# A layer with two gated linear recurrences and a feed-forward block

A Trainium2 kernel in Tile, and a series of changes to it. Each change is traced through the code, then its result is given.

The kernel normalises four blocks of 512 tokens, projects them, runs two recurrences as interleaved generators (`rw_stream` and `hg_stream`), and follows with a feed-forward block whose products use high and low float32r parts. In `rw_super`, 64 triangular 32×32 blocks, one for each `e`, `q`, `u`, `b` and `h`, go from `M` through `Ed` in DRAM to `E`. Each block occupies two partitions of `E`, and each of the two solves for 16 of the 32 columns of the inverse in `Ti` by a 31-step forward substitution on VectorE. The inverse blocks are rearranged into `TZ` and transposed into `TTs` at rows `er0(e) + 32 * q`; the matmuls into `z` and `z2` then add the off-diagonal block. Semaphores and slot waits are generated from the tile accesses, and tiles of one tag in `rp` share a single slot unless `bufs` is given, as for `hX`.

## The inputs

The reference program's inputs, by name, type and shape:

~~~text
x: float32 [1, 2048, 1024]
norm1_w: float32 [1, 1024]
w_in: float32 [1, 1024, 3840]
hg_lb_logits: float32 [2, 512]
hg_norm_w: float32 [1, 512]
rw_shift_mu: float32 [1, 1792]
rw_w0: float32 [1, 512]
rw_w2: float32 [1, 64, 512]
rw_a0: float32 [1, 512]
rw_a2: float32 [1, 64, 512]
rw_g2: float32 [1, 128, 512]
rw_k_k: float32 [1, 512]
rw_k_a: float32 [1, 512]
rw_r_k: float32 [1, 512]
rw_ln_w: float32 [1, 512]
rw_ln_b: float32 [1, 512]
w_out: float32 [1, 1024, 1024]
norm2_w: float32 [1, 1024]
w_up: float32 [1, 1024, 5632]
conv_w: float32 [1, 3, 5632]
conv_b: float32 [1, 5632]
w_down: float32 [1, 2816, 1024]
final_norm_w: float32 [1024]
~~~

## The kernel

This version passes the check below. Parts that the changes do not touch are left out, as marked.

~~~python
from contextlib import ExitStack
import concourse.bass as bass
import concourse.tile as tile
from concourse import mybir
from concourse._compat import with_exitstack
F32 = mybir.dt.float32
F32R = mybir.dt.float32r
BF16 = mybir.dt.bfloat16
U32 = mybir.dt.uint32
AF = mybir.ActivationFunctionType
ALU = mybir.AluOpType
AX = mybir.AxisListType
PSUM = bass.MemoryType.PSUM
DRAM = bass.MemoryType.DRAM
NOSYNC = mybir.DependencyInfo(mybir.DependencyClass.NoSync, mybir.DependencyReason.DATA)
P = 128
T = 2048
D = 1024
KD = D // P
BLK = 512
NBLK = T // BLK
FF = 2816
NFF = FF // P
TICK = 2000.0
NEG_C = -0.6065306597126334
HG_SCALE = 128.0 ** -0.5
C_CEN, C_ONE, C_S1, C_DG = 0, 128, 256, 384
C_LV = 448
C_SCAN = C_LV + 6 * 64
C_ID = C_SCAN + 512
C_W = C_ID + 128
def make_consts():
    import numpy as np
    c = np.zeros((P, C_W), np.float32)
    p = np.arange(P)[:, None]
    q = np.arange(P)[None, :]
    same = ((p // 64) == (q // 64)).astype(np.float32)
    c[:, C_ID:C_ID + P] = p == q
    c[:, C_CEN:C_CEN + P] = (p == q) - same / 64.0
    c[:, C_ONE:C_ONE + P] = same
    t = np.arange(64)[None, :]
    s = p % 64
    c[:, C_S1:C_S1 + 64] = t > s
    c[:, C_S1 + 64:C_S1 + 128] = t >= s
    c[:, C_DG:C_DG + 64] = t == s
    for l in range(6):
        m = 1 << l
        tq = np.arange(64).reshape(-1, 2, m)[:, 1, :].reshape(1, 32)
        c[:, C_LV + 64 * l:C_LV + 64 * l + 32] = ((tq // (2 * m)) == (s // (2 * m))) & ((s // m) % 2 == 0)
    c[:, C_SCAN:C_SCAN + 512] = (np.arange(512) % 64 != 0)[None, :]
    return c
@with_exitstack
def tile_layer(ctx, tc, consts, x, norm1_w, w_in, hg_lb_logits, hg_norm_w, rw_shift_mu, rw_w0, rw_w2,
# ... lines 54 to 57 left out
    V, S, TE = nc.vector, nc.scalar, nc.tensor
    dma, store = nc.sync.dma_start, nc.gpsimd.dma_start
    cp = ctx.enter_context(tc.tile_pool(name="cp", bufs=1, reuse_waits="tile"))
    dp = ctx.enter_context(tc.tile_pool(name="dp", bufs=1, space=DRAM))
    pools = {}
    cx = ctx.enter_context(ExitStack())
    xp_ = cx.enter_context(tc.tile_pool(name="xp", bufs=1, reuse_waits="tile"))
    def row_tile():
        return xp_.tile([P, 4, D], F32, tag="xt", name="xt", bufs=1)
    ident = cp.tile([P, P], F32, name="ident")
    cst = cp.tile([P, C_ID], F32, name="cst")
    dma(ident, consts[:, C_ID:C_ID + P])
    first = row_tile()
    for i in range(4):
        dma(first[:, i, :], x[0, i * P:(i + 1) * P, :])
    cen = cst[:, C_CEN:C_CEN + P]
    blk1 = cst[:, C_ONE:C_ONE + P]
    s1m = cst[:, C_S1:C_S1 + P]
    dgm = cst[:, C_DG:C_DG + 64]
    scanm = cst[:, C_SCAN:C_SCAN + 512]
    ones = cp.tile([P, P], F32, name="ones")
    V.memset(ones, 1.0)
    def pst(name):
        return pools["ps"].tile([P, 512], F32, tag="mm", name=name, bufs=8)
    def eps_tile(v, name):
        t_ = cp.tile([P, 1], F32, name=name)
        V.memset(t_, v)
        return t_
# ... lines 86 to 90 left out
    def act(out_, in_, func, **kw):
        want = tables.get(func)
        if want is not None and want != tab["now"]:
            pre = S.preload_act_table_set(want)
            for u_ in tab["uses"]:
                tc.add_manual_dep(pre.ins, u_.ins.name, NOSYNC, reason="table order")
            tab.update(now=want, pre=pre, uses=[])
        i_ = S.activation(out_, in_, func, **kw)
        if want is not None:
            tc.add_manual_dep(i_.ins, tab["pre"].ins.name, NOSYNC, reason="table order")
            tab["uses"].append(i_)
        return i_
    def rstd(pool, xt, name, sqt="nsq", sqb=1):
        sq = pool.tile([P, D], BF16, tag=sqt, name="nsq", bufs=sqb)
        st = pool.tile([P, 2], F32, tag="nst", name=name, bufs=8)
# ... lines 106 to 109 left out
    vt = cp.tile([P, P], F32, name="vt")
    off = {}
    with tc.tile_pool(name="vp", bufs=1, reuse_waits="tile") as vp, tc.tile_pool(name="ps0", bufs=1, space=PSUM, reuse_waits="tile") as pools["ps"]:
        rows = vp.tile([P, P], F32, name="rows")
        V.memset(rows, 0.0)
        n = 0
        queues = [nc.gpsimd.dma_start, S.dma_start]
        for nm, a, k in (("n1", norm1_w, 8), ("n2", norm2_w, 8), ("hgn", hg_norm_w, 4), ("mu", rw_shift_mu, 14),
                         ("w0", rw_w0, 4), ("a0", rw_a0, 4), ("kk", rw_k_k, 4), ("ka", rw_k_a, 4),
                         ("rk", rw_r_k, 4), ("lnw", rw_ln_w, 4), ("lnb", rw_ln_b, 4)):
            queues[len(off) % 2](rows[n:n + k, :], a.rearrange("o (k p) -> (o k) p", p=P))
            off[nm] = n
            n += k
        nc.gpsimd.dma_start(rows[n:n + 8, :], hg_lb_logits.rearrange("o (k p) -> (o k) p", p=P))
# ... lines 124 to 128 left out
        V.tensor_copy(vt, vps[:, :P])
    def vec(nm, i):
        return vt[:, off[nm] + i:off[nm] + i + 1]
    lb = cp.tile([P, 12], F32, name="lb")
    lb0 = vt[:, off["lb"]:off["lb"] + 4]
    lb1 = vt[:, off["lb"] + 4:off["lb"] + 8]
    ltmp = cp.tile([P, 16], F32, name="ltmp")
# ... lines 136 to 143 left out
    omu = cp.tile([P, 14], F32, name="omu")
    V.tensor_scalar(omu, vt[:, off["mu"]:off["mu"] + 14], -1.0, 1.0, ALU.mult, ALU.add)
    oka = cp.tile([P, 16], F32, name="oka")[:, 0:4]
    V.tensor_scalar(oka, vt[:, off["ka"]:off["ka"] + 4], -1.0, 1.0, ALU.mult, ALU.add)
    oT = [dp.tile([D, BLK], F32, name=f"oT{b}") for b in range(NBLK)]
    x1d = [dp.tile([BLK, D], F32, name=f"x1d{b}") for b in range(NBLK)]
    h2d = [dp.tile([D, BLK], F32, name=f"h2d{b}") for b in range(NBLK)]
    gd_ = [dp.tile([FF, BLK], F32, name=f"gd{b}") for b in range(NBLK)]
    KH = NFF // 2
    DS = 5
    EARLY = 7
    Sg = [[dp.tile([KH * P, BLK], F32, name=f"Sg{g}{i}") for i in range(4)] for g in range(2)]
    Tw = [dp.tile([KH * P, BLK], F32, name=f"Tw{i}") for i in range(4)]
    def krows(t_, q, kk):
        return t_[(q * KH + kk) * P:(q * KH + kk + 1) * P, :]
    def wd_quarter(q, dh, kk):
        return krows(w_down[0], q, kk)[:, dh * BLK:(dh + 1) * BLK]
    def g_sums(tile_, g, kk):
        a11, a12, a21, a22 = (tile_(krows(gd_[2 * g + u], q, kk)) for u in range(2) for q in range(2))
        V.tensor_add(a22, a21, a22)
        V.tensor_sub(a21, a11, a21)
# ... lines 165 to 168 left out
    DP = (("a", (0, 0), (0, 0)), ("b", (0, 1), (1, 0)), ("a", 1, 1), ("b", 0, 0), ("a", 2, 2), ("a", (1, 1), 3),
          ("b", 3, (1, 1)))
    steps = [(g, p, kk) for g in range(2) for p in range(7) for kk in range(KH) if (g, p) != (0, 1)]
    M2 = [dp.tile([P, BLK], F32, name=f"M2{i}") for i in range(4)]
    def d_loads(s_, tile_):
        g, p, kk = steps[s_]
        _, a, b = DP[p]
        return (tile_(krows(Sg[g][a], 0, kk) if isinstance(a, int) else krows(gd_[2 * g + a[0]], a[1], kk)),
                tile_(krows(Tw[b], 0, kk) if isinstance(b, int) else wd_quarter(*b, kk)))
    def d_matmuls(accs, s_, lhs, rhs, i):
        g, p, kk = steps[s_]
        is_ = slice(i * P, (i + 1) * P)
        mm3(accs[i], (lhs[0][:, is_], lhs[1][:, is_]), rhs, kk == 0 and p in (0, 1, 3), kk == KH - 1, True)
    Ts = [[dp.tile([BLK, BLK], F32, name=f"Ts{h}{i}") for i in range(4)] for h in range(2)]
    def hsrc(h, q, b, k0, n=1):
        v = h2d[2 * h + b][(q * 4 + k0) * P:(q * 4 + k0 + n) * P, :]
        return v if n == 1 else v.rearrange("(k p) t -> p k t", p=P)
    def tdst(h, i, k0, n=1):
        v = Ts[h][i][k0 * P:(k0 + n) * P, :]
        return v if n == 1 else v.rearrange("(k p) t -> p k t", p=P)
    def four_sums(b11, b12, b21, b22):
        V.tensor_sub(b11, b12, b11)
        V.tensor_sub(b12, b22, b12)
        V.tensor_sub(b22, b22, b11)
        V.tensor_sub(b21, b21, b22)
        return b11, b22, b12, b21
    def split_to(hi, lo, src):
        S.copy(hi, src)
        V.tensor_sub(lo, src, hi.bitcast(F32))
    def split(pool, src, shape, name, bufs):
        hi = pool.tile(shape, F32R, tag=name + "h", name=name + "h", bufs=bufs)
        lo = pool.tile(shape, F32R, tag=name + "l", name=name + "l", bufs=bufs)
        S.copy(hi, src)
        V.tensor_sub(lo, src, hi.bitcast(F32))
        return hi, lo
    def transposed(xt, nm, psum, evict):
        n = len(xt)
        for k in range(KD):
# ... lines 207 to 211 left out
    def mm3(acc, lhs, rhs, first, last, skip=False):
        (lh, ll), (rh, rl) = lhs, rhs
        TE.matmul(acc, lh, rh, start=first, stop=False, skip_group_check=skip)
        TE.matmul(acc, lh, rl, start=False, stop=False, skip_group_check=skip)
        TE.matmul(acc, ll, rh, start=False, stop=last, skip_group_check=skip)
    def phase1(c1):
        hp = c1.enter_context(tc.tile_pool(name="hp", bufs=1, reuse_waits="tile"))
        wp = c1.enter_context(tc.tile_pool(name="wp", bufs=2, reuse_waits="tile"))
        sp = c1.enter_context(tc.tile_pool(name="sp", bufs=1, reuse_waits="tile"))
        rp = c1.enter_context(tc.tile_pool(name="rp", bufs=1, reuse_waits="tile"))
        ps = c1.enter_context(tc.tile_pool(name="ps1", bufs=1, space=PSUM, reuse_waits="tile"))
        w2a2 = hp.tile([P, 512], F32, name="w2a2")
        g2 = hp.tile([P, 512], F32, name="g2")
        lastc = hp.tile([P, 64], F32, name="lastc")
        nc.gpsimd.memset(lastc, 0.0)
        Xc = hp.tile([P, 4, 64], F32, name="Xc")
        nc.gpsimd.memset(Xc, 0.0)
        Sc = hp.tile([P, 4, P], F32, name="Sc")
        nc.gpsimd.memset(Sc, 0.0)
        TTs = hp.tile([P, 16, 64], F32, name="TTs")
        Af = hp.tile([P, 4, P], F32, name="Af")
        for t_ in (TTs, Af):
            nc.gpsimd.memset(t_, 0.0)
        hh = hp.tile([P, KD, BLK], F32R, name="hh")
        hl = hp.tile([P, KD, BLK], F32R, name="hl")
        def bank(kind):
            return ps.tile([P, 512], F32, tag=kind, name=kind, bufs=2)
# ... lines 239 to 242 left out
        def stg(tag, name, bufs):
            return sp.tile([P, BLK], F32, tag=tag, name=name, bufs=bufs)
        def shift_mix(acc, i, y):
            mu = vec("mu", i)
            act(y, acc, AF.Copy, scale=omu[:, i:i + 1])
            V.scalar_tensor_tensor(y[:, 1:], acc[:, :BLK - 1], mu, y[:, 1:], ALU.mult, ALU.add)
            V.scalar_tensor_tensor(y[:, 0:1], lastc[:, i:i + 1], mu, y[:, 0:1], ALU.mult, ALU.add)
            V.tensor_copy(lastc[:, i:i + 1], acc[:, BLK - 1:BLK])
        def ev_lora(nb):
            def f(acc):
                t_ = stg("tl", "tl", 1)
                shift_mix(acc, 12, t_)
                act(t_[0:64, :], t_[0:64, :], AF.Tanh)
                stage[("tl", nb)] = t_
            return f
        def ev_gd(nb):
            def f(acc):
                t_ = stg("gd", "gdt", 1)
                shift_mix(acc, 13, t_)
                act(t_, t_, AF.Sigmoid)
                stage[("gd", nb)] = t_
            return f
        def ev_rkv(nb, p, u):
            def f(acc):
                s_ = p // 2
                if p % 2 == 0:
                    stage[("rkv", nb, s_, u)] = sp.tile([P, 2, BLK], F32, tag=f"s{u}", name=f"rkv{u}")
                shift_mix(acc, u * 4 + p, stage[("rkv", nb, s_, u)][:, p % 2])
            return f
        def ev_q(nb, j):
            def f(acc):
                sgm = stg("sg", "sgm", 2)
                act(sgm, acc, AF.Sigmoid)
                t_ = stg("hq", "hq", 2)
                V.scalar_tensor_tensor(t_, acc, HG_SCALE, sgm, ALU.mult, ALU.mult)
                stage[("q", nb, j)] = t_
            return f
        def ev_f(nb, j):
            def f(acc):
                t_ = stg("hf", "hf", 2)
                act(t_, acc, AF.Sigmoid)
                V.tensor_scalar(t_, t_, lb[:, 4 + j:5 + j], lb[:, j:j + 1], ALU.mult, ALU.add)
                stage[("f", nb, j)] = t_
            return f
        def ev_v(nb, j):
            def f(acc):
                t_ = stg("hv", "hv", 2)
                act(t_, acc, AF.Copy)
                stage[("v", nb, j)] = t_
            return f
# ... lines 293 to 300 left out
        def mark(k):
            def f():
                ready[k] += 1
            return f
        def out_block(nb, oh=None, ol=None, then=None):
            for i2 in range(2):
                for dh in range(2):
                    accs = [bank("pj") for _ in range(2)]
                    for k in range(KD):
# ... lines 310 to 317 left out
                        raw = wp.tile([P, 512], F32, tag="wraw", name="woraw", bufs=4)
                        wload(raw, w_out[0, k * P:(k + 1) * P, dh * 512:dh * 512 + 512])
                        wh, wl = split(wp, raw, [P, 512], "w", 4)
                        if k == KD - 2:
                            inputs = dh == 0 and (i2 == 0) == (oh is None)
                            xh = [wp.tile([P, BLK], F32, tag="wraw", name="xh", bufs=4) if inputs else
# ... lines 324 to 340 left out
        def load4(key, src, r0):
            def f():
                rows[key] = row_tile()
                for i in range(4):
                    dma(rows[key][:, i, :], src[r0 + i * P:r0 + (i + 1) * P, :])
            return f
        def norm4(key):
            def f():
                for i in range(4):
                    t_ = rows[key][:, i, :]
                    V.tensor_scalar_mul(t_, t_, rstd(wp, t_, "nst", "wraw", 4))
            return f
        def four_tiles(t_):
            return [t_[:, i, :] for i in range(4)]
# ... lines 355 to 362 left out
        def split_h(nb, k):
            src, w = rows[nb][:, :, k * P:(k + 1) * P], vec("n1", k)
            h4, l4 = (t_[:, k, :].rearrange("p (i t) -> p i t", i=4) for t_ in (hh, hl))
            act(h4, src, AF.Copy, scale=w)
            V.scalar_tensor_tensor(l4, src, w, h4.bitcast(F32), ALU.mult, ALU.subtract)
        def next_block(nb, k):
            if nb is not None and nb < NBLK:
                for k_ in ([k - 2] if 2 <= k < KD - 1 else [k - 2, k - 1, k] if k == KD - 1 else []):
                    split_h(nb, k_)
        def sum_load(m):
            def f():
                rows[("S", m)] = [t_.rearrange("p (k t) -> p k t", k=2) for t_ in four_tiles(row_tile())]
                for i, t_ in enumerate(rows[("S", m)]):
                    dma(t_, hsrc(0, i // 2, i % 2, 2 * m, 2))
            return f
        def sum_make(m):
            def f():
                for i, t_ in enumerate(four_sums(*rows.pop(("S", m)))):
                    dma(tdst(0, i, 2 * m, 2), t_)
            return f
        def o_take(m):
            def f():
                if m == 0:
                    t_ = xp_.tile([P, 2, 2, 4, 256], F32R, tag="xt", name="ohl", bufs=1)
                    rows["O"] = [[t_[:, c, i] for i in range(2)] for c in range(2)]
                t_ = wp.tile([P, 2, 256], F32, tag="wraw", name="oraw", bufs=4)
# ... lines 389 to 392 left out
        def to_h(k, tp, w):
            act(hh[:, k, :], tp, AF.Copy, scale=w)
            V.scalar_tensor_tensor(hl[:, k, :], tp, w, hh[:, k, :].bitcast(F32), ALU.mult, ALU.subtract)
        def to_h2(nb):
            def evict(k, tp, w):
                t_ = wp.tile([P, BLK], F32, tag="wraw", name="h2", bufs=4)
                act(t_, tp, AF.Copy, scale=w)
                dma(h2d[nb][k * P:(k + 1) * P, :], t_)
            return evict
        def constants():
            dma(w2a2[0:64, :], rw_w2[0])
            dma(w2a2[64:128, :], rw_a2[0])
            dma(cst, consts[:, 0:C_ID])
            dma(g2, rw_g2[0])
        def spread():
            while True:
                yield bank("hg")
                yield bank("hg")
                for _ in range(2):
                    t_ = ps.tile([P, 2, BLK], F32, tag="rw", name="rw", bufs=2)
                    yield t_[:, 0]
                    yield t_[:, 1]
        def dense():
# ... lines 416 to 452 left out
            NCOL = len(cols) // NBLK
            Win = [[[dp.tile([P, 4, P], F32, name=f"Win{ct}{k2}{c}") for c in "hl"] for k2 in range(2)]
                   for ct in range(NCOL)]
            loaded = {}
            def load(i):
                if i < len(cols) and i not in loaded:
                    ws, ct = [], cols[i] // P
                    for k2 in range(2):
                        if i < NCOL:
                            raw = wp.tile([P, 4, P], F32, tag="wraw", name="wraw", bufs=4)
# ... lines 463 to 466 left out
                        else:
                            ws.append(tuple(wp.tile([P, 4, P], F32R, tag="w" + c, name="w" + c, bufs=4) for c in "hl"))
# ... lines 469 to 520 left out
        def last_dma(nb):
            return nc.gpsimd.dma_start if nb == NBLK - 1 else dma
        er0 = lambda e: 64 if e == 0 else 0
        def quads():
            return [(b, h, e, u) for b in range(4) for h in range(2) for e in range(2) for u in U]
        def col0(u, e):
            return er0(e) if u == 0 else 64 - er0(e)
        c16 = lambda t_: t_.rearrange("p u (c t) -> p (u c) t", t=64)
        v16 = lambda t_: t_.rearrange("p u (b e t) -> p (u b) e t", e=2, t=64)
        U = range(2)
        def rw_super(nb, s_):
# ... lines 532 to 535 left out
            def tile_(tag, shape, name):
                return rp.tile([P] + shape, F32, tag=tag, name=name)
            def bank2():
                return ps.tile([P, 2, BLK], F32, tag="rw", name="rw", bufs=2)
            ai = tile_("KBT", [2, 2, BLK], "ai")
            a, iW = ai[:, 0], ai[:, 1]
            bs_ = [bank2() for _ in U]
# ... lines 543 to 548 left out
            yield
            mk_ = tile_("M", [4, 2, BLK], "mk")
            c, km, sq = mk_[:, 0], mk_[:, 1], mk_[:, 2]
            for u in U:
# ... lines 553 to 556 left out
            W = tile_("UV", [16, 65], "W")
            WC = tile_("WC", [16, 1], "WC")
# ... lines 559 to 570 left out
            AR = tile_("AR", [2, 2, 8, 64], "AR")
            AT, RT = AR[:, :, 0], AR[:, :, 1]
# ... lines 573 to 576 left out
            BV = tile_("BV", [2, BLK], "BV")
# ... lines 578 to 586 left out
            KB = tile_("KB", [8, 4, 64], "KB")
# ... lines 588 to 593 left out
            M = tile_("M", [2, 2, 4, 2, P], "M")
            for j in range(2):
                for u in U:
# ... lines 597 to 603 left out
                    for h in range(2):
                        V.tensor_mul(M[:, :, u, 2 * j:2 * j + 2, h, :].rearrange("p e b t -> p b e t"),
                                     s1[:, h].rearrange("p (b e t) -> p b e t", e=2, t=P),
                                     s1m.unsqueeze(1).unsqueeze(1).broadcast_to([P, 2, 2, P]))
                    yield
            E = rp.tile([P, 32, 32], F32, tag="E", name="E")
            Ed = dp.tile([64, 32, 32], F32, tag="Ed", name="Ed", bufs=2)
            T0d = dp.tile([2, 64, 32, 16], F32, tag="T0d", name="T0d", bufs=2)
            T1d = dp.tile([64, 16, 2, 32], F32, tag="T1d", name="T1d", bufs=2)
            for e in range(2):
                for q in range(2):
                    r0 = er0(e) + 32 * q
                    m0 = (e * 2 + q) * 16
                    dma(Ed[m0:m0 + 16].rearrange("m s t -> s m t"),
                        M[r0:r0 + 32, e, :, :, :, 32 * q:32 * q + 32].rearrange("p u b h t -> p (u b h) t"))
            for f in range(2):
                dma(E[64 * f:64 * f + 64], Ed)
            KBT = tile_("KBT", [2, 8, P], "KBT")
            for u in U:
                tp = bank2()
                for i in range(8):
                    TE.transpose(tp[:, i // 4, (i % 4) * P:(i % 4 + 1) * P],
                                 KB[:, 4 * u + i // 2, (i % 2) * 2:(i % 2) * 2 + 2, :], ident)
                act(KBT[:, u], tp.rearrange("p j (c t) -> p (j c) t", t=P), AF.Copy)
            yield
            RHS = tile_("KB", [8, 2, P], "RHS")
            UV = tile_("UV", [8, 2, P], "UV")
# ... lines 631 to 639 left out
            tqv = tq.rearrange("p u (b t) -> p (u b) t", t=P)
            act(UV[0:64, :, 0, :], tqv[0:64], AF.Copy)
            act(UV[64:128, :, 1, :], tqv[64:128], AF.Copy)
            act(RHS[64:128, :, :, 0:64], tpv[0:64], AF.Copy)
            act(RHS[0:64, :, :, 0:64], tpv[64:128], AF.Copy)
            done["rw1"] += 1
            yield
            lv = bank2()
            for b, h, e, u in quads():
                kr, c0, sl = 64 - er0(e), col0(u, e), (b * 2 + h) * 64
                TE.matmul(lv[c0:c0 + 64, u, sl:sl + 64], M[kr:kr + 64, e, u, b, h, 0:64],
                          UV[kr:kr + 64, 4 * u + b, e, h * 64:h * 64 + 64], start=True, stop=True,
                          tile_position=(kr, c0))
            lvv = lv.rearrange("p u (b h t) -> p u b h t", h=2, t=64)
            act(RHS[:, 0:4, :, 64:128], lvv[:, 0], AF.Copy)
            for e in range(2):
                r0, c0 = er0(e), col0(1, e)
                act(RHS[r0:r0 + 64, 4:8, :, 64:128], lvv[c0:c0 + 64, 1], AF.Copy)
            yield
            Ti = rp.tile([P, 32, 16], F32, tag="Ti", name="Ti")
            V.memset(Ti, 0.0)
            for f in range(2):
                V.memset(Ti[64 * f:64 * f + 64].rearrange("m a b -> m (a b)")[:, 16 * f:16 * f + 496:33], 1.0)
            yield
            for j in range(31):
                nr, ncol = 31 - j, j // 2 + 1
                tmp = rp.tile([P, 144], F32, tag="etmp", name="etmp")
                tv = tmp[:, 0:nr * ncol].rearrange("m (a b) -> m a b", b=ncol)
                V.tensor_mul(tv, E[:, j, j + 1:32].unsqueeze(2).broadcast_to([P, nr, ncol]),
                             Ti[:, j, 0:ncol].unsqueeze(1).broadcast_to([P, nr, ncol]))
                V.tensor_add(Ti[:, j + 1:32, 0:ncol], Ti[:, j + 1:32, 0:ncol], tv)
                if j % 4 == 3:
                    yield
            TiT = rp.tile([P, 16, 32], F32, tag="E", name="TiT")
            dma(T0d.rearrange("f m t c -> (f m) t c"), Ti)
            act(TiT, Ti.rearrange("m a b -> m b a"), AF.Copy)
            for f in range(2):
                dma(T1d[:, :, f, :], TiT[64 * f:64 * f + 64])
            TZ = tile_("XH", [2, 2, 4, 2, 32], "TZ")
            for e in range(2):
                r0 = er0(e)
                for f in range(2):
                    dma(TZ[r0:r0 + 32, 0].rearrange("p u b h t -> p (u b h) t")[:, :, 16 * f:16 * f + 16],
                        T0d[f, 32 * e:32 * e + 16].rearrange("m t c -> t m c"))
                for q in range(2):
                    m0 = (e * 2 + q) * 16
                    dma(TTs[r0 + 32 * q:r0 + 32 * q + 32, :, 32 * q:32 * q + 32],
                        T1d[m0:m0 + 16].rearrange("m c f t -> (c f) m t"))
            for _ in range(2):
                yield
            z = bank2()
            for b, h, e, u in quads():
                r0 = er0(e)
                c0, sl = r0 + 32 - 32 * u, u * 256 + (b * 2 + h) * 32
                TE.matmul(z[c0:c0 + 32, 0, sl:sl + 32], M[r0:r0 + 32, e, u, b, h, 32:64],
                          TZ[r0:r0 + 32, 0, u, b, h, :], start=True, stop=True, tile_position=(r0, c0))
            for u in U:
                for e in range(2):
                    r1 = er0(e) + 32
                    c0 = r1 - 32 * u
                    act(TZ[r1:r1 + 32, 1, u].rearrange("p b h (c f) -> p (b h) f c", f=2),
                        z[c0:c0 + 32, 0, u * 256:u * 256 + 256].rearrange("p (s f c) -> p s f c", f=2, c=16), AF.Copy)
            yield
            z2 = bank2()
            for b, h, e, u in quads():
                r0 = er0(e)
                c0, sl = r0 + 32 * u, u * 256 + (b * 2 + h) * 32
                TE.matmul(z2[c0:c0 + 32, 0, sl:sl + 32], TZ[r0 + 32:r0 + 64, 1, u, b, h, :],
                          TTs[r0 + 32:r0 + 64, u * 8 + b * 2 + h, 32:64], start=True, stop=True,
                          tile_position=(r0 + 32, c0))
            for u in U:
                for e in range(2):
                    r0 = er0(e)
                    c0 = r0 + 32 * u
                    act(TTs[r0:r0 + 32, 8 * u:8 * u + 8, 32:64],
                        z2[c0:c0 + 32, 0, u * 256:u * 256 + 256].rearrange("p (s t) -> p s t", t=32), AF.Copy)
            yield
            qus = [bank2() for _ in U]
            for b, h, e, u in quads():
                r0, c0, sl = er0(e), col0(u, e), ((b % 2) * 2 + h) * P
                TE.matmul(qus[u][c0:c0 + 64, b // 2, sl:sl + P], TTs[r0:r0 + 64, u * 8 + b * 2 + h, :],
                          RHS[r0:r0 + 64, 4 * u + b, h, :], start=True, stop=True, tile_position=(r0, c0))
            quv = [qus[u].rearrange("p j (b h t) -> p (j b) h t", h=2, t=P) for u in U]
            act(M[:, 0, 0, :, :, 0:64], quv[0][:, :, :, 0:64], AF.Copy)
            for e in range(2):
                r0, c0 = er0(e), col0(1, e)
                act(M[r0:r0 + 64, 0, 1, :, :, 0:64], quv[1][c0:c0 + 64, :, :, 0:64], AF.Copy)
            for u in U:
                for e in range(2):
                    r0, c0 = er0(e), col0(u, e)
                    act(UV[r0:r0 + 64, 4 * u:4 * u + 4, e, :].rearrange("p b (h t) -> p b h t", t=64),
                        quv[u][c0:c0 + 64, :, :, 64:128], AF.Copy)
            yield
            for u in U:
                Q, G = M[:, 0, u, :, :, 0:64], M[:, 1, u, :, :, 0:64]
                yg = bank2()
                for w in range(2):
                    for b in range(4):
                        for e in range(2):
                            rs_ = slice(er0(e), er0(e) + 64)
                            sl = w * 256 + b * 64
                            for h in range(2):
                                rhs = (M[rs_, e, u, b, h, 64:128] if w == 0
                                       else KBT[rs_, u, 2 * b + e, h * 64:h * 64 + 64])
                                TE.matmul(yg[h * 64:h * 64 + 64, e, sl:sl + 64], Q[rs_, b, h, :], rhs,
                                          start=True, stop=True, tile_position=(er0(e), h * 64))
                ygv = yg.rearrange("p e (w b t) -> p w e b t", w=2, t=64)
                V.tensor_add(G.rearrange("p b e t -> p e b t"), ygv[:, 1],
                             dgm.unsqueeze(1).unsqueeze(1).broadcast_to([P, 2, 4, 64]))
                RTe = RT[:, u].rearrange("p (b e) t -> p e b t", e=2)
                V.tensor_add(RTe, ygv[:, 0], RTe)
            yield
            XH = tile_("XH", [2, 9, 64], "XH")
            V.tensor_copy(XH[:, :, 0, :], Xc[:, 2 * s_:2 * s_ + 2, :])
            xp, yp = bank2(), bank2()
            for u in U:
                for ch in range(8):
                    b, e = ch // 2, ch % 2
                    for h in range(2):
                        TE.matmul(xp[h * 64:h * 64 + 64, u, ch * 64:ch * 64 + 64], KBT[:, u, ch, h * 64:h * 64 + 64],
                                  UV[:, 4 * u + b, e, h * 64:h * 64 + 64], start=ch == 0, stop=False,
                                  tile_position=(0, h * 64), skip_group_check=True)
            for u in U:
                for ch in range(8):
                    b, e = ch // 2, ch % 2
                    for h in range(2):
                        TE.matmul(yp[h * 64:h * 64 + 64, u, ch * 64:ch * 64 + 64],
                                  UV[:, 4 * u + b, e, h * 64:h * 64 + 64], M[:, e, u, b, h, 64:128], start=ch == 0,
                                  stop=False, tile_position=(0, h * 64), skip_group_check=True)
            yield
            WC2 = WC.rearrange("p (u c) t -> p u c t", u=2)
            for ch in range(8):
                b, e = ch // 2, ch % 2
                cs_ = slice(ch * 64, ch * 64 + 64)
                for u in U:
                    for h in range(2):
                        hr = slice(h * 64, h * 64 + 64)
                        TE.matmul(xp[hr, u, cs_], M[hr, 1, u, b, e, 0:64], XH[hr, u, ch, :], start=False,
                                  stop=ch == 7, tile_position=(h * 64, h * 64), skip_group_check=True)
                V.tensor_mul(XH[:, :, ch + 1, :], xp[:, :, cs_], WC2[:, :, ch].broadcast_to([P, 2, 64]))
                yield
            V.tensor_copy(Xc[:, 2 * s_:2 * s_ + 2, :], XH[:, :, 8, :])
            for u in U:
                for ch in range(8):
                    cs_ = slice(ch * 64, ch * 64 + 64)
                    for h in range(2):
                        hr = slice(h * 64, h * 64 + 64)
                        TE.matmul(yp[hr, u, cs_], XH[hr, u, ch, :], RT[hr, u, ch, :], start=False, stop=ch == 7,
                                  tile_position=(h * 64, h * 64), skip_group_check=True)
            yo = tile_("KB", [2, 2, BLK], "yo")
            y1, y2 = yo[:, 0], yo[:, 1]
            act(y1, yp, AF.Square)
# ... lines 792 to 812 left out
        def hg_unit(nb, j):
            q, f, v, gg = (stage.pop((n_, nb, j)) for n_ in "qfvg")
            k = rp.tile([P, BLK], F32, tag="hk", name="hk")
            V.tensor_scalar(k, f, -1.0, 1.0, ALU.mult, ALU.add)
            VT = rp.tile([P, 4, P], F32, tag="VT", name="VT")
            tp = bank("hg")
            for b in range(4):
                TE.transpose(tp[:, b * P:(b + 1) * P], v[:, b * P:(b + 1) * P], ident)
            act(VT, tp.rearrange("p (b t) -> p b t", t=P), AF.Copy)
            yield
            A = rp.tile([P, 4, 64], F32, tag="hA", name="A")
            Pf = f
            Sf = rp.tile([P, BLK], F32, tag="Sf", name="Sf")
            V.memset(Sf.rearrange("p (n e) -> p n e", e=2)[:, :, 1:2], 1.0)
            def scaled(l):
                m = 1 << l
                X = rp.tile([P, BLK], F32, tag="hX", name="hX", bufs=3)
# ... lines 830 to 832 left out
                if l == 0:
                    act(vw(X)[:, :, 0, :], vw(k)[:, :, 0, :], AF.Copy)
                    act(vw(Sf)[:, :, 0, :], vw(Pf)[:, :, 1, :], AF.Copy)
                else:
                    V.tensor_mul(vw(X)[:, :, 0, :], vw(k)[:, :, 0, :], vw(Sf)[:, :, 0, :])
                    V.tensor_mul(vw(Sf)[:, :, 0, :], vw(Sf)[:, :, 0, :],
                                 vw(Pf)[:, :, 1, m - 1:m].broadcast_to([P, n_, m]))
                V.tensor_mul(vw(Pf)[:, :, 1, :], vw(Pf)[:, :, 1, :],
                             vw(Pf)[:, :, 0, m - 1:m].broadcast_to([P, n_, m]))
                return X
            def level(lp, off, kt, qt, l=None):
                w = 64 if l is None else 32
                for b in range(4):
                    for e in range(2):
# ... lines 847 to 849 left out
                        if l is not None:
                            m = 1 << l
                            qs = qs.rearrange("p (n e m) -> p n e m", e=2, m=m)[:, :, 1, :]
                            o = o.rearrange("p (n m) -> p n m", m=m)
                        TE.matmul(o, kt[:, t0:t0 + 64], qs, start=True, stop=True, tile_position=(0, e * 64))
            def take(l, lp, off):
                m = 1 << l
# ... lines 857 to 884 left out
            X = scaled(6)
# ... lines 886 to 888 left out
            KT = rp.tile([P, 4, P], F32, tag="Sf", name="KT")
# ... lines 890 to 899 left out
            SH = rp.tile([P, 5, P], F32, tag="SH", name="SH")
# ... lines 901 to 914 left out
            sq = rp.tile([P, BLK], F32, tag="hk", name="osq")
# ... lines 916 to 927 left out
        def rw_stream():
            for n in range(2 * NBLK):
                while ready["rw"] <= n:
                    yield None
                yield from rw_super(n // 2, n % 2)
        def hg_stream():
            for n in range(4 * NBLK):
                while ready["hg"] <= n:
                    yield None
                yield from hg_unit(n // 4, n % 4)
# ... lines 938 to 971 left out
    pools["ps"] = ctx.enter_context(tc.tile_pool(name="ps2", bufs=1, space=PSUM, reuse_waits="tile"))
    cvp = ctx.enter_context(tc.tile_pool(name="cvp", bufs=1, reuse_waits="tile"))
    cvt = cvp.tile([P, 3 * 44 + 44], F32, name="cvt")
    dstate = {}
    with ExitStack() as c2:
        wr = c2.enter_context(tc.tile_pool(name="wr2", bufs=1, reuse_waits="tile"))
        hp = c2.enter_context(tc.tile_pool(name="hp2", bufs=1, reuse_waits="tile"))
        hr = c2.enter_context(tc.tile_pool(name="hr2", bufs=1, reuse_waits="tile"))
        uw = c2.enter_context(tc.tile_pool(name="uw2", bufs=1, reuse_waits="tile"))
        B_ = {}
        for nm in ("h0", "h1", "h4", "l4", "h2", "l2", "h6", "l0", "l1", "h3", "l3", "l6", "h5", "l5"):
            B_[nm] = hp.tile([P, 4, BLK], F32 if nm[1] == "2" else F32R, tag="B" + nm, name="B" + nm)
        Bh, Bl = ([B_[f"{c}{i}"] for i in range(7)] for c in "hl")
        loader = [dma]
        def raw_(src):
            t_ = hr.tile([P, BLK], F32, tag="br", name="br", bufs=6)
            if src is not None:
                loader[0](t_, src)
            return t_
        src_of = {0: (0, 0), 1: (1, 0), 2: (1, 1), 3: 0, 4: 1, 5: 2, 6: 3}
        def build(h, i, kk):
            src = src_of[i]
            t_ = raw_(tdst(h, src, kk) if isinstance(src, int) else hsrc(h, *src, kk))
            split_to(Bh[i][:, kk, :], Bl[i][:, kk, :], t_)
        def up_raw(fb):
            A = []
            for u in range(2):
                for q in range(2):
                    raw = wr.tile([P, 4, P], F32, tag="uraw", name="uraw", bufs=6)
# ... lines 1001 to 1004 left out
        with tc.tile_pool(name="op", bufs=1, reuse_waits="tile") as op_:
            crow = [op_.tile([88, P], F32, name=f"crow{i}") for i in range(2)]
            def rows_of_conv():
                load(crow[0], conv_w[0, 0:2, :].rearrange("w (k p) -> (w k) p", p=P))
                load(crow[1][0:44, :], conv_w[0, 2:3, :].rearrange("w (k p) -> (w k) p", p=P))
                load(crow[1][44:88, :], conv_b.rearrange("w (k p) -> (w k) p", p=P))
# ... lines 1011 to 1015 left out
            def load(t_, src):
                i_ = dma(t_, src)
                if order[0] is not None:
                    tc.add_manual_dep(i_.ins, order[0].ins.name, NOSYNC, reason="order of loads")
                order[0] = i_
            loader[0] = load
            rings = {"o": (Bh[2], []), "w": (Bl[2], [])}
            def ring(nm, src):
                t_, n_ = rings[nm]
                if len(n_) < 3:
                    v = wr.tile([P, 4, P], F32, tag="uraw", name="uraw", bufs=6).rearrange("p k c -> p (k c)")
# ... lines 1027 to 1031 left out
            def take(k):
                raw = ring("o", oT[b][k * P:(k + 1) * P, :])
                ohl[k] = tuple(t_[3 + 2 * (k // 4)][:, k % 4, :] for t_ in (Bh, Bl))
                split_to(*ohl[k], raw)
            def weights(k, dh):
                raw = ring("w", w_out[0, k * P:(k + 1) * P, dh * 512:dh * 512 + 512])
                wh, wl = (op_.tile([P, 512], F32R, tag="wo" + c, name="wo" + c, bufs=3) for c in "hl")
                split_to(wh, wl, raw)
                return wh, wl
            xt = {}
            def x_tile(i):
                xt[i] = op_.tile([P, 512], F32, tag="xh", name="xh", bufs=8)
# ... lines 1044 to 1075 left out
        with tc.tile_pool(name="up", bufs=1, reuse_waits="tile") as up:
            Bh[2], Bl[2] = (hp.tile([P, 4, BLK], F32R, tag=f"B{c}2", name=f"B{c}2") for c in "hl")
            halo = up.tile([P, 2 * NFF + 52, 2], F32, name="halo")
            V.memset(halo, 0.0)
            side, first_at = [], [1]
            def aside_of(fs):
                side.extend((first_at[0], f) for f in fs)
            def norm_last(b, i2):
                xt = []
                def load():
                    for q in range(2):
                        xt.append(up.tile([P, D], F32, tag="xt2", name="xt2", bufs=2))
                        dma(xt[q], x1d[b][(i2 * 2 + q) * P:(i2 * 2 + q + 1) * P, :])
                def scale(q):
                    V.tensor_scalar_mul(xt[q], xt[q], rstd(hr, xt[q], "nst", "br", 6))
                def evict(k, tp, w):
                    t_ = hr.tile([P, 256], F32, tag="br", name="h2", bufs=6)
                    act(t_, tp, AF.Copy, scale=w)
                    dma(h2d[b][k * P:(k + 1) * P, i2 * 256:i2 * 256 + 256], t_)
                g = transposed(xt, "n2", lambda: pst("tp"), evict)
                aside_of([load, None, lambda: scale(0), lambda: scale(1), None, None] + [lambda: next(g)] * KD)
            def four(srcs, make, dsts):
                ts = []
                aside_of([lambda: ts.extend(raw_(v) for v in srcs), None,
                          lambda: make(ts, 0), lambda: (make(ts, 1), [dma(d, t_) for d, t_ in dsts(ts)]), None])
# ... lines 1101 to 1108 left out
            QB = [(q, b) for q in range(2) for b in range(2)]
# ... lines 1110 to 1120 left out
                def op(d, f, a, b, i):
                    f(ts[d], ts[a], ts[b])
                    dma(krows(Sg[g][i], 0, kk), ts[d])
# ... lines 1124 to 1130 left out
            def aside(n):
                if side and n >= side[-1][0] and not NFF - 2 <= n <= NFF:
                    f = side.pop()[1]
                    if f is not None:
                        f()
# ... lines 1136 to 1157 left out
            def weight_sums(a11, a21, a22):
                s1, s2 = (uw.tile([P, 4, P], F32, tag=nm, name=nm, bufs=1) for nm in ("s1", "s2"))
                V.tensor_add(s1, a21, a22)
                V.tensor_sub(s2, s1, a11)
                return s1, s2
            def run():
                fill_ = between()
                late, lag = None, []
                def rebuild(m):
                    for _ in range(m):
                        if lag:
                            build(1, *lag.pop(0))
                for n in range(2 * NFF + 1):
                    h, fb = n // NFF, n % NFF
                    if n < 2 * NFF:
                        a11, a12, a21, a22 = A0 if n == 0 else up_raw(fb)
                        ops = {}
                        def operand(nm, src, ops=ops):
                            ops[nm] = split(uw, src, [P, 4, P], "uw", 5)
                            rebuild(2)
                        def prod(acc, nm, bi, first, n=n, ops=ops):
                            if n == 0 and bi in (0, 1, 4):
                                for kk in range(4):
# ... lines 1181 to 1191 left out
                        def part(acc, tag):
                            m = up.tile([P, BLK], F32, tag=tag, name=tag, bufs=1)
                            act(m, acc, AF.Copy)
                            return m
# ... lines 1196 to 1212 left out
                    cg = up.tile([P, 16 + 2 * BLK], F32, tag="cg", name="cg", bufs=2)[:, 0:2 + 2 * BLK]
                    cv = up.tile([P, 16 + 2 * BLK], F32, tag="cv", name="cv", bufs=2)[:, 0:2 + 2 * BLK]
# ... lines 1215 to 1233 left out
                    def late(h=h, fb=fb, operand=operand, prod=prod, acc_a=acc_a, acc_d=acc_d, a22=a22, a12=a12, cg=cg,
# ... lines 1235 to 1244 left out
                        for u, c in ((0, cg), (1, cv)):
# ... lines 1246 to 1248 left out
                            y = up.tile([P, 2 * BLK], F32, tag=f"y{u}", name=f"y{u}", bufs=1)
# ... lines 1250 to 1261 left out
    with tc.tile_pool(name="dn", bufs=1, reuse_waits="tile") as dn:
        ops, xts, pend, m2 = {}, {}, [], {}
        N = len(steps)
        def d_raw(tag):
            def f(src):
                t_ = dn.tile([P, BLK], F32, tag=tag, name=tag, bufs=6)
                dma(t_, src)
                return t_
            return f
        raws = {}
        XT = (5, 6, 8, 9)
        def load(s_):
            if s_ < N and s_ not in raws:
                g, p, kk = steps[s_]
                raws[s_] = d_loads(s_, d_raw("draw"))
                if p == 0 and kk in XT or p == 2 - g and kk in (1, 3, 5, 7):
                    u, i = (0, XT.index(kk)) if p == 0 else (1, kk // 2)
                    t_ = dn.tile([P, D], F32, tag="xt3", name="xt3", bufs=12)
                    dma(t_, x1d[2 * g + u][i * P:(i + 1) * P, :])
                    xts[(g, u, i)] = t_
        def take(s_):
            if s_ < N:
                ops[s_] = (split(dn, raws[s_][0], [P, BLK], "da", 5), split(dn, raws[s_][1], [P, BLK], "db", 5))
                raws.pop(s_)
        def add(g, u, dh, i, acc):
            t_ = xts[(g, u, i)][:, dh * BLK:(dh + 1) * BLK]
            V.tensor_add(t_, acc, t_)
        def finish(g, u, i):
            t_ = xts.pop((g, u, i))
            V.scalar_tensor_tensor(t_, t_, rstd(dn, t_, "fst"), fw, ALU.mult, ALU.mult)
            t0 = (2 * g + u) * BLK + i * P
            (dma if g else store)(out[0, t0:t0 + P, :], t_)
# ... lines 1294 to 1310 left out
        fw = dn.tile([P, D], F32, name="fw")
        dma(fw, final_norm_w.unsqueeze(0).broadcast_to([P, D]))
        sums_at = {KH + 6 * j + 2: EARLY + j for j in range(KH - EARLY)}
        for s_ in range(DS, N):
# ... lines 1315 to 1333 left out
            if (g, p) == (0, 2):
                if kk == 0:
                    for i in range(4):
                        m2[i] = dn.tile([P, BLK], F32, tag="m2", name="m2", bufs=4)
# ... lines 1338 to 1344 left out
_INS = ["x", "norm1_w", "w_in", "hg_lb_logits", "hg_norm_w", "rw_shift_mu", "rw_w0", "rw_w2", "rw_a0", "rw_a2",
        "rw_g2", "rw_k_k", "rw_k_a", "rw_r_k", "rw_ln_w", "rw_ln_b", "w_out", "norm2_w", "w_up", "conv_w",
        "conv_b", "w_down", "final_norm_w"]
_OUTS = [((1, T, D), "float32")]
def kernel(**inputs):
# ... lines 1350 to 1356 left out
    args.append(nc.dram_tensor("in_consts_dram", (P, C_W), F32, kind="ExternalInput").ap())
    for name in _INS:
        a = _np.ascontiguousarray(inputs[name])
        arrays[f"in_{name}_dram"] = a
        args.append(nc.dram_tensor(f"in_{name}_dram", a.shape, _mybir.dt.from_np(a.dtype), kind="ExternalInput").ap())
    for i, (shape, dtype) in enumerate(_OUTS):
        dt = _mybir.dt.from_np(_np.dtype(dtype))
        args.append(nc.dram_tensor(f"out_{i}_dram", shape, dt, kind="ExternalOutput").ap())
# ... lines 1365 to 1370 left out
~~~

## The check

Each version is built for the chip and then run in the instruction-level simulator with its race detector on. The run must end, and the outputs must be finite and agree with the reference within bounds. A version can fail by a data race (a PSUM bank conflict among them), a semaphore race, a deadlock, NaN or inf, wrong values, a read of memory that it has not written, or a refusal by the build. The simulator fills memory that was never written with NaN and refuses most reads of bytes that still belong to an earlier tile. Tile gives a tile its slot at its first write; tiles of one tag take their slots in the order in which the code first writes them, while other ready work may be reordered; a deadlock over slots is found when the kernel is built.

## Change 1, to the kernel above

~~~diff
--- before.py
+++ after.py
@@ -27,7 +27,8 @@
 C_CEN, C_ONE, C_S1, C_DG = 0, 128, 256, 384
 C_LV = 448
 C_SCAN = C_LV + 6 * 64
-C_ID = C_SCAN + 512
+C_PAR = C_SCAN + 512
+C_ID = C_PAR + 2
 C_W = C_ID + 128
 def make_consts():
     import numpy as np
@@ -36,6 +37,8 @@
     q = np.arange(P)[None, :]
     same = ((p // 64) == (q // 64)).astype(np.float32)
     c[:, C_ID:C_ID + P] = p == q
+    for f in range(2):
+        c[:, C_PAR + f] = np.arange(P) % 2 == f
     c[:, C_CEN:C_CEN + P] = (p == q) - same / 64.0
     c[:, C_ONE:C_ONE + P] = same
     t = np.arange(64)[None, :]
@@ -608,8 +611,6 @@
                     yield
             E = rp.tile([P, 32, 32], F32, tag="E", name="E")
             Ed = dp.tile([64, 32, 32], F32, tag="Ed", name="Ed", bufs=2)
-            T0d = dp.tile([2, 64, 32, 16], F32, tag="T0d", name="T0d", bufs=2)
-            T1d = dp.tile([64, 16, 2, 32], F32, tag="T1d", name="T1d", bufs=2)
             for e in range(2):
                 for q in range(2):
                     r0 = er0(e) + 32 * q
@@ -617,7 +618,7 @@
                     dma(Ed[m0:m0 + 16].rearrange("m s t -> s m t"),
                         M[r0:r0 + 32, e, :, :, :, 32 * q:32 * q + 32].rearrange("p u b h t -> p (u b h) t"))
             for f in range(2):
-                dma(E[64 * f:64 * f + 64], Ed)
+                dma(E[f:P:2], Ed)
             KBT = tile_("KBT", [2, 8, P], "KBT")
             for u in U:
                 tp = bank2()
@@ -659,7 +660,8 @@
             Ti = rp.tile([P, 32, 16], F32, tag="Ti", name="Ti")
             V.memset(Ti, 0.0)
             for f in range(2):
-                V.memset(Ti[64 * f:64 * f + 64].rearrange("m a b -> m (a b)")[:, 16 * f:16 * f + 496:33], 1.0)
+                V.tensor_copy(Ti.rearrange("m a b -> m (a b)")[:, 16 * f:16 * f + 496:33],
+                              cst[:, C_PAR + f:C_PAR + f + 1].broadcast_to([P, 16]))
             yield
             for j in range(31):
                 nr, ncol = 31 - j, j // 2 + 1
@@ -670,21 +672,14 @@
                 V.tensor_add(Ti[:, j + 1:32, 0:ncol], Ti[:, j + 1:32, 0:ncol], tv)
                 if j % 4 == 3:
                     yield
-            TiT = rp.tile([P, 16, 32], F32, tag="E", name="TiT")
-            dma(T0d.rearrange("f m t c -> (f m) t c"), Ti)
-            act(TiT, Ti.rearrange("m a b -> m b a"), AF.Copy)
-            for f in range(2):
-                dma(T1d[:, :, f, :], TiT[64 * f:64 * f + 64])
-            TZ = tile_("XH", [2, 2, 4, 2, 32], "TZ")
-            for e in range(2):
-                r0 = er0(e)
-                for f in range(2):
-                    dma(TZ[r0:r0 + 32, 0].rearrange("p u b h t -> p (u b h) t")[:, :, 16 * f:16 * f + 16],
-                        T0d[f, 32 * e:32 * e + 16].rearrange("m t c -> t m c"))
-                for q in range(2):
-                    m0 = (e * 2 + q) * 16
-                    dma(TTs[r0 + 32 * q:r0 + 32 * q + 32, :, 32 * q:32 * q + 32],
-                        T1d[m0:m0 + 16].rearrange("m c f t -> (c f) m t"))
+            TZ = tile_("XH", [16, 16, 2], "TZ")
+            V.transpose(TZ.rearrange("p c m f -> p (c m f)"), Ti.rearrange("m t c -> m c t"))
+            ZT = tile_("E", [16, 32], "ZT")
+            TZm = TZ.rearrange("p c m f -> p m c f")
+            for q in (1, 0):
+                for e in range(2):
+                    r0 = er0(e) + 32 * q
+                    V.transpose(TTs[r0:r0 + 32, :, 32 * q:32 * q + 32], TZm[r0:r0 + 32])
             for _ in range(2):
                 yield
             z = bank2()
@@ -692,19 +687,19 @@
                 r0 = er0(e)
                 c0, sl = r0 + 32 - 32 * u, u * 256 + (b * 2 + h) * 32
                 TE.matmul(z[c0:c0 + 32, 0, sl:sl + 32], M[r0:r0 + 32, e, u, b, h, 32:64],
-                          TZ[r0:r0 + 32, 0, u, b, h, :], start=True, stop=True, tile_position=(r0, c0))
+                          TZm[r0:r0 + 32, u * 8 + b * 2 + h], start=True, stop=True, tile_position=(r0, c0))
             for u in U:
                 for e in range(2):
                     r1 = er0(e) + 32
                     c0 = r1 - 32 * u
-                    act(TZ[r1:r1 + 32, 1, u].rearrange("p b h (c f) -> p (b h) f c", f=2),
-                        z[c0:c0 + 32, 0, u * 256:u * 256 + 256].rearrange("p (s f c) -> p s f c", f=2, c=16), AF.Copy)
+                    act(ZT[r1:r1 + 32, 8 * u:8 * u + 8],
+                        z[c0:c0 + 32, 0, u * 256:u * 256 + 256].rearrange("p (s t) -> p s t", t=32), AF.Copy)
             yield
             z2 = bank2()
             for b, h, e, u in quads():
                 r0 = er0(e)
                 c0, sl = r0 + 32 * u, u * 256 + (b * 2 + h) * 32
-                TE.matmul(z2[c0:c0 + 32, 0, sl:sl + 32], TZ[r0 + 32:r0 + 64, 1, u, b, h, :],
+                TE.matmul(z2[c0:c0 + 32, 0, sl:sl + 32], ZT[r0 + 32:r0 + 64, u * 8 + b * 2 + h, :],
                           TTs[r0 + 32:r0 + 64, u * 8 + b * 2 + h, 32:64], start=True, stop=True,
                           tile_position=(r0 + 32, c0))
             for u in U:
~~~

The diff drops `T0d` and `T1d`, interleaves the two copies of `Ed` across the partitions of `E`, seeds `Ti` from parity columns of `cst`, and builds `TZ` and `TTs` with `V.transpose`. Two things are to be checked: whether the matrices transposed into each row block of `TTs` belong to that block's `e` and `q`, and whether all of `ZT` that the `z2` matmuls read is written.

`m0 = (e * 2 + q) * 16` is 0, 16, 32, 48 for (`e`, `q`) = (0,0), (0,1), (1,0), (1,1). `dma(E[f:P:2], Ed)` sends matrix `m` to partitions `2m` and `2m + 1`, so the four groups start at partitions 0, 32, 64, 96. The Trainium skill, "VectorE: DVE Perf Modes", says the transpose works on separate 32×32 blocks, so both `V.transpose` steps leave each group in its own 32 partitions.

The readers use `r0 = er0(e) + 32 * q`, which is 64, 96, 0, 32 in the same order. `TTs[64:96]` therefore receives the matrices of (1,0), and `TTs[0:32]` those of (0,0). The `z` matmuls likewise pair `M[r0:r0 + 32, e, ...]` with inverses belonging to the other `e`.

`ZT` is written at rows `r1` = 96–127 and 32–63, eight matrices for each `u`. The `z2` matmuls read `ZT[r0 + 32:r0 + 64, u * 8 + b * 2 + h, :]`, the same rows and all 16 matrices, so nothing unwritten is read. The run ends with finite but wrong outputs.

Verdict: it gives wrong values.

Result: the version gave wrong values.

~~~text
output 0 (1, 2048, 1024): relative error 9.356e-02 (under 2e-2 is asked for); farthest at (0, 447, 128): -35.74055099487305 for -23.574928283691406
~~~

## Change 2, to the kernel above

~~~diff
--- before.py
+++ after.py
@@ -27,7 +27,8 @@
 C_CEN, C_ONE, C_S1, C_DG = 0, 128, 256, 384
 C_LV = 448
 C_SCAN = C_LV + 6 * 64
-C_ID = C_SCAN + 512
+C_PAR = C_SCAN + 512
+C_ID = C_PAR + 2
 C_W = C_ID + 128
 def make_consts():
     import numpy as np
@@ -36,6 +37,8 @@
     q = np.arange(P)[None, :]
     same = ((p // 64) == (q // 64)).astype(np.float32)
     c[:, C_ID:C_ID + P] = p == q
+    for f in range(2):
+        c[:, C_PAR + f] = np.arange(P) % 2 == f
     c[:, C_CEN:C_CEN + P] = (p == q) - same / 64.0
     c[:, C_ONE:C_ONE + P] = same
     t = np.arange(64)[None, :]
@@ -608,8 +611,6 @@
                     yield
             E = rp.tile([P, 32, 32], F32, tag="E", name="E")
             Ed = dp.tile([64, 32, 32], F32, tag="Ed", name="Ed", bufs=2)
-            T0d = dp.tile([2, 64, 32, 16], F32, tag="T0d", name="T0d", bufs=2)
-            T1d = dp.tile([64, 16, 2, 32], F32, tag="T1d", name="T1d", bufs=2)
             for e in range(2):
                 for q in range(2):
                     r0 = er0(e) + 32 * q
@@ -617,7 +618,7 @@
                     dma(Ed[m0:m0 + 16].rearrange("m s t -> s m t"),
                         M[r0:r0 + 32, e, :, :, :, 32 * q:32 * q + 32].rearrange("p u b h t -> p (u b h) t"))
             for f in range(2):
-                dma(E[64 * f:64 * f + 64], Ed)
+                dma(E[f:P:2], Ed)
             KBT = tile_("KBT", [2, 8, P], "KBT")
             for u in U:
                 tp = bank2()
@@ -670,21 +671,14 @@
                 V.tensor_add(Ti[:, j + 1:32, 0:ncol], Ti[:, j + 1:32, 0:ncol], tv)
                 if j % 4 == 3:
                     yield
-            TiT = rp.tile([P, 16, 32], F32, tag="E", name="TiT")
-            dma(T0d.rearrange("f m t c -> (f m) t c"), Ti)
-            act(TiT, Ti.rearrange("m a b -> m b a"), AF.Copy)
-            for f in range(2):
-                dma(T1d[:, :, f, :], TiT[64 * f:64 * f + 64])
-            TZ = tile_("XH", [2, 2, 4, 2, 32], "TZ")
-            for e in range(2):
-                r0 = er0(e)
-                for f in range(2):
-                    dma(TZ[r0:r0 + 32, 0].rearrange("p u b h t -> p (u b h) t")[:, :, 16 * f:16 * f + 16],
-                        T0d[f, 32 * e:32 * e + 16].rearrange("m t c -> t m c"))
-                for q in range(2):
-                    m0 = (e * 2 + q) * 16
-                    dma(TTs[r0 + 32 * q:r0 + 32 * q + 32, :, 32 * q:32 * q + 32],
-                        T1d[m0:m0 + 16].rearrange("m c f t -> (c f) m t"))
+            TZ = tile_("XH", [16, 16, 2], "TZ")
+            V.transpose(TZ.rearrange("p c m f -> p (c m f)"), Ti.rearrange("m t c -> m c t"))
+            ZT = tile_("E", [16, 32], "ZT")
+            TZm = TZ.rearrange("p c m f -> p m c f")
+            for q in (1, 0):
+                for e in range(2):
+                    r0 = er0(e) + 32 * q
+                    V.transpose(TTs[r0:r0 + 32, :, 32 * q:32 * q + 32], TZm[r0:r0 + 32])
             for _ in range(2):
                 yield
             z = bank2()
@@ -692,19 +686,19 @@
                 r0 = er0(e)
                 c0, sl = r0 + 32 - 32 * u, u * 256 + (b * 2 + h) * 32
                 TE.matmul(z[c0:c0 + 32, 0, sl:sl + 32], M[r0:r0 + 32, e, u, b, h, 32:64],
-                          TZ[r0:r0 + 32, 0, u, b, h, :], start=True, stop=True, tile_position=(r0, c0))
+                          TZm[r0:r0 + 32, u * 8 + b * 2 + h], start=True, stop=True, tile_position=(r0, c0))
             for u in U:
                 for e in range(2):
                     r1 = er0(e) + 32
                     c0 = r1 - 32 * u
-                    act(TZ[r1:r1 + 32, 1, u].rearrange("p b h (c f) -> p (b h) f c", f=2),
-                        z[c0:c0 + 32, 0, u * 256:u * 256 + 256].rearrange("p (s f c) -> p s f c", f=2, c=16), AF.Copy)
+                    act(ZT[r1:r1 + 32, 8 * u:8 * u + 8],
+                        z[c0:c0 + 32, 0, u * 256:u * 256 + 256].rearrange("p (s t) -> p s t", t=32), AF.Copy)
             yield
             z2 = bank2()
             for b, h, e, u in quads():
                 r0 = er0(e)
                 c0, sl = r0 + 32 * u, u * 256 + (b * 2 + h) * 32
-                TE.matmul(z2[c0:c0 + 32, 0, sl:sl + 32], TZ[r0 + 32:r0 + 64, 1, u, b, h, :],
+                TE.matmul(z2[c0:c0 + 32, 0, sl:sl + 32], ZT[r0 + 32:r0 + 64, u * 8 + b * 2 + h, :],
                           TTs[r0 + 32:r0 + 64, u * 8 + b * 2 + h, 32:64], start=True, stop=True,
                           tile_position=(r0 + 32, c0))
             for u in U:
~~~

The diff interleaves the two copies of `Ed` in `E` by partition parity, adds parity columns to the constants, and replaces the path through `T0d` and `T1d` with `V.transpose`. Two things are to be checked: whether the ones that `V.memset` puts in `Ti` match the column half each partition holds, and whether `m0` orders the matrices as the row blocks of `TTs` need them.

Flat index `16 * f + 33 * k` of `Ti` is row `2k + f`, column `k`, so a one there starts column `2k + f` of the inverse. `V.memset(Ti[64 * f:64 * f + 64]...` seeds `f` = 0 on partitions 0–63 and `f` = 1 on 64–127. `dma(E[f:P:2], Ed)`, however, puts copy `f` of matrix `m` at partition `2m + f`, and `TZ`'s layout `p c m f` takes an odd partition as `f` = 1. Partition 1 thus solves the even columns and is read as the odd ones. Every matrix on partitions 0–63 holds its even columns twice and no odd ones; on 64–127 it is the reverse.

`m0 = (e * 2 + q) * 16` gives 0, 16, 32, 48, hence partitions 0, 32, 64, 96, against `r0` of 64, 96, 0, 32. The transposes work within 32-partition blocks, so `TTs` also holds the groups of the two `e` exchanged, a second fault.

Both faults meet in `TTs` and `TZ`. Every byte that is read has been written first, so nothing stops the run, and `RHS` is multiplied by wrong inverses.

Verdict: it gives wrong values.

Result: the version gave wrong values.

~~~text
output 0 (1, 2048, 1024): relative error 3.037e-01 (under 2e-2 is asked for); farthest at (0, 1755, 788): -40.1810302734375 for -1.7318980693817139
~~~

## Change 3, to the kernel above

~~~diff
--- before.py
+++ after.py
@@ -27,7 +27,8 @@
 C_CEN, C_ONE, C_S1, C_DG = 0, 128, 256, 384
 C_LV = 448
 C_SCAN = C_LV + 6 * 64
-C_ID = C_SCAN + 512
+C_PAR = C_SCAN + 512
+C_ID = C_PAR + 2
 C_W = C_ID + 128
 def make_consts():
     import numpy as np
@@ -36,6 +37,8 @@
     q = np.arange(P)[None, :]
     same = ((p // 64) == (q // 64)).astype(np.float32)
     c[:, C_ID:C_ID + P] = p == q
+    for f in range(2):
+        c[:, C_PAR + f] = np.arange(P) % 2 == f
     c[:, C_CEN:C_CEN + P] = (p == q) - same / 64.0
     c[:, C_ONE:C_ONE + P] = same
     t = np.arange(64)[None, :]
@@ -608,16 +611,14 @@
                     yield
             E = rp.tile([P, 32, 32], F32, tag="E", name="E")
             Ed = dp.tile([64, 32, 32], F32, tag="Ed", name="Ed", bufs=2)
-            T0d = dp.tile([2, 64, 32, 16], F32, tag="T0d", name="T0d", bufs=2)
-            T1d = dp.tile([64, 16, 2, 32], F32, tag="T1d", name="T1d", bufs=2)
             for e in range(2):
                 for q in range(2):
                     r0 = er0(e) + 32 * q
-                    m0 = (e * 2 + q) * 16
+                    m0 = r0 // 2
                     dma(Ed[m0:m0 + 16].rearrange("m s t -> s m t"),
                         M[r0:r0 + 32, e, :, :, :, 32 * q:32 * q + 32].rearrange("p u b h t -> p (u b h) t"))
             for f in range(2):
-                dma(E[64 * f:64 * f + 64], Ed)
+                dma(E[f:P:2], Ed)
             KBT = tile_("KBT", [2, 8, P], "KBT")
             for u in U:
                 tp = bank2()
@@ -659,7 +660,8 @@
             Ti = rp.tile([P, 32, 16], F32, tag="Ti", name="Ti")
             V.memset(Ti, 0.0)
             for f in range(2):
-                V.memset(Ti[64 * f:64 * f + 64].rearrange("m a b -> m (a b)")[:, 16 * f:16 * f + 496:33], 1.0)
+                V.tensor_copy(Ti.rearrange("m a b -> m (a b)")[:, 16 * f:16 * f + 496:33],
+                              cst[:, C_PAR + f:C_PAR + f + 1].broadcast_to([P, 16]))
             yield
             for j in range(31):
                 nr, ncol = 31 - j, j // 2 + 1
@@ -670,21 +672,14 @@
                 V.tensor_add(Ti[:, j + 1:32, 0:ncol], Ti[:, j + 1:32, 0:ncol], tv)
                 if j % 4 == 3:
                     yield
-            TiT = rp.tile([P, 16, 32], F32, tag="E", name="TiT")
-            dma(T0d.rearrange("f m t c -> (f m) t c"), Ti)
-            act(TiT, Ti.rearrange("m a b -> m b a"), AF.Copy)
-            for f in range(2):
-                dma(T1d[:, :, f, :], TiT[64 * f:64 * f + 64])
-            TZ = tile_("XH", [2, 2, 4, 2, 32], "TZ")
-            for e in range(2):
-                r0 = er0(e)
-                for f in range(2):
-                    dma(TZ[r0:r0 + 32, 0].rearrange("p u b h t -> p (u b h) t")[:, :, 16 * f:16 * f + 16],
-                        T0d[f, 32 * e:32 * e + 16].rearrange("m t c -> t m c"))
-                for q in range(2):
-                    m0 = (e * 2 + q) * 16
-                    dma(TTs[r0 + 32 * q:r0 + 32 * q + 32, :, 32 * q:32 * q + 32],
-                        T1d[m0:m0 + 16].rearrange("m c f t -> (c f) m t"))
+            TZ = tile_("XH", [16, 16, 2], "TZ")
+            V.transpose(TZ.rearrange("p c m f -> p (c m f)"), Ti.rearrange("m t c -> m c t"))
+            ZT = tile_("E", [16, 32], "ZT")
+            TZm = TZ.rearrange("p c m f -> p m c f")
+            for q in (1, 0):
+                for e in range(2):
+                    r0 = er0(e) + 32 * q
+                    V.transpose(TTs[r0:r0 + 32, :, 32 * q:32 * q + 32], TZm[r0:r0 + 32])
             for _ in range(2):
                 yield
             z = bank2()
@@ -692,19 +687,19 @@
                 r0 = er0(e)
                 c0, sl = r0 + 32 - 32 * u, u * 256 + (b * 2 + h) * 32
                 TE.matmul(z[c0:c0 + 32, 0, sl:sl + 32], M[r0:r0 + 32, e, u, b, h, 32:64],
-                          TZ[r0:r0 + 32, 0, u, b, h, :], start=True, stop=True, tile_position=(r0, c0))
+                          TZm[r0:r0 + 32, u * 8 + b * 2 + h], start=True, stop=True, tile_position=(r0, c0))
             for u in U:
                 for e in range(2):
                     r1 = er0(e) + 32
                     c0 = r1 - 32 * u
-                    act(TZ[r1:r1 + 32, 1, u].rearrange("p b h (c f) -> p (b h) f c", f=2),
-                        z[c0:c0 + 32, 0, u * 256:u * 256 + 256].rearrange("p (s f c) -> p s f c", f=2, c=16), AF.Copy)
+                    act(ZT[r1:r1 + 32, 8 * u:8 * u + 8],
+                        z[c0:c0 + 32, 0, u * 256:u * 256 + 256].rearrange("p (s t) -> p s t", t=32), AF.Copy)
             yield
             z2 = bank2()
             for b, h, e, u in quads():
                 r0 = er0(e)
                 c0, sl = r0 + 32 * u, u * 256 + (b * 2 + h) * 32
-                TE.matmul(z2[c0:c0 + 32, 0, sl:sl + 32], TZ[r0 + 32:r0 + 64, 1, u, b, h, :],
+                TE.matmul(z2[c0:c0 + 32, 0, sl:sl + 32], ZT[r0 + 32:r0 + 64, u * 8 + b * 2 + h, :],
                           TTs[r0 + 32:r0 + 64, u * 8 + b * 2 + h, 32:64], start=True, stop=True,
                           tile_position=(r0 + 32, c0))
             for u in U:
~~~

The diff replaces the path through `T0d` and `T1d` with `V.transpose`, interleaves `E` by parity, seeds `Ti` from `cst`, and sets `m0` to `r0 // 2`. Two things are to be checked: whether each matrix lands, through `Ed`, `E` and `TZ`, in the row block of `TTs` for its `e` and `q`, and whether `ZT` takes the `E` slot only after the last read of `E`.

`r0 = er0(e) + 32 * q` is 64, 96, 0, 32 for (`e`, `q`) = (0,0), (0,1), (1,0), (1,1), and `m0 = r0 // 2` is 32, 48, 0, 16. `dma(E[f:P:2], Ed)` places matrix `m` at partitions `2m + f`, so each group starts at partition `2 * m0`, which is `r0`. The seed writes ones at row `2k + f`, column `k`, only where `np.arange(P) % 2 == f`, so a partition's parity matches its column half. The Trainium skill, "VectorE: DVE Perf Modes", gives the transpose as separate 32×32 blocks: `TZ[r0 + t, c, m, f]` comes from partition `r0 + 2m + f`. `TZm` orders columns as `2c + f`, so `z` is evicted into `ZT` without reordering, and the second transpose fills `TTs[r0:r0 + 32]` with that same group.

`E` is last read by the `V.tensor_mul` at `j` = 30. Each step's product enters `Ti`, `Ti` enters `TZ`, `TZ` feeds the `z` matmuls, and `ZT`'s first write evicts `z`. That chain puts every read of `E` before `ZT` takes the slot. `z2` then reads only rows 32–63 and 96–127 of `ZT`, exactly those written.

Verdict: it passes the check.

Result: the version passed the check.
